# A change to a kernel

A Trainium2 kernel in raw Bass. Each change is traced through the code before it is run; then its result is given, and at the end why.

## The inputs

From the reference program:

~~~python
D_MODEL = 1024
BATCH = 1
SEQ = 1024
DEPTH = 1
N_MIXERS = 2
EPS = 1e-6
ATT_Q_HEADS = 16
ATT_KV_HEADS = 4
ATT_GROUP = ATT_Q_HEADS // ATT_KV_HEADS
ATT_HEAD_DIM = 64
WINDOW = 128
ATT_BLOCK = 128
REL_BUCKETS = 32
REL_MAX_DIST = 128
RET_HEADS = 4
RET_QK_DIM = D_MODEL // RET_HEADS
RET_V_DIM = 2 * RET_QK_DIM
RET_CHUNK = 128
ROPE_BASE = 10000.0
FFN_HIDDEN = -(-8 * D_MODEL // (3 * 256)) * 256
CHUNK = 64
N_MOD = 6
M_HEADS = 4
M_QK_DIM = 128
M_V_DIM = 256
M_QK_WIDTH = M_HEADS * M_QK_DIM
M_V_WIDTH = M_HEADS * M_V_DIM
CONV_WIDTH = 4
A_HEADS = 8
Q_LORA = 384
KV_LORA = 256
QK_NOPE = 128
QK_ROPE = 64
V_HEAD = 128
A_V_WIDTH = A_HEADS * V_HEAD
ROPE_THETA = 10000.0
Q_BLOCK = 128
N_BRANCHES = 2
IN_SIZES = (M_QK_WIDTH, M_QK_WIDTH, M_V_WIDTH, M_V_WIDTH, M_HEADS, M_HEADS,
            Q_LORA, KV_LORA, QK_ROPE, N_BRANCHES * D_MODEL)
D_IN = sum(IN_SIZES)
IN_SPLIT_POINTS = tuple(sum(IN_SIZES[:i + 1]) for i in range(len(IN_SIZES) - 1))
N_GROUPS = 4
def setup_inputs(seed=0):
    out = dict(first_inputs(seed))
    for name, value in second_inputs(seed + 1).items():
        if name != "x":
            out[name + "_2"] = value
    return out
def setup_inputs(seed=0):
    import zlib
    import numpy as np
    out = dict(_drawn_inputs(seed))
    spreads = {}
    factors = {'att_sink': 64.0,
     'mix_norm_pre': 3.931,
     'mix_norm_post': 2.864,
     'ffn_norm_pre': 2.675,
     'ffn_norm_post': 3.423,
     'mod_b_2': 3.458,
     'norm1_g_2': 8.0,
     'conv_b_2': 8.0,
     'igate_b_2': 64.0,
     'fgate_b_2': 7.545,
     'q_norm_g_2': 8.0,
     'kv_norm_g_2': 8.0,
     'w_uq_2': 3.751,
     'norm2_g_2': 5.39,
     'b_group_2': 7.762,
     'b_router_2': 8.0,
     'final_norm_g_2': 7.517}
    for name, (base, spread) in spreads.items():
        noise = np.random.default_rng([zlib.crc32(name.encode()), seed]).standard_normal(out[name].shape)
        drawn = base * np.exp(spread * noise) if base else spread * noise
        out[name] = __import__('jax').numpy.asarray(drawn.astype(out[name].dtype))
    for name, factor in factors.items():
        out[name] = (out[name] * factor).astype(out[name].dtype)
    return out
~~~

## The kernel

This version passes the check below. Parts that the changes do not touch are left out, as marked.

~~~python
from contextlib import ExitStack
import numpy as np
import concourse.bass as bass
from concourse import mybir
F32 = mybir.dt.float32
F32R = mybir.dt.float32r
I32 = mybir.dt.int32
U32 = mybir.dt.uint32
ACT = mybir.ActivationFunctionType
ALU = mybir.AluOpType
AX = mybir.AxisListType
P = 128
D = 1024
KD = D // P
S = 1024
NB = S // P
HALF = 512
EPS = 1e-6
FFN = 2816
KF = FFN // P
KIB = 1024
BASE = 16512
X_AT = BASE
A_AT = X_AT + 32 * KIB
B_AT = A_AT + 64 * KIB
W_AT = B_AT + 64 * KIB
C_AT = W_AT + 24 * KIB
FREE_AT = C_AT + 4 * KIB
# ... lines 29 to 33 left out
        self.psum = ctx.enter_context(nc.psum_tensor("psum", [P, 8, HALF], F32))
# ... lines 35 to 43 left out
    def place(self, name, shape, dt, at):
        return self.nc.alloc_sbuf_tensor_at(name, shape, dt, offset=at)
# ... lines 46 to 56 left out
        hi = self.place(name + "_w_hi", [P, 2, kw], F32R, at)
        lo = self.place(name + "_w_lo", [P, 2, kw], F32R, at + 8 * kw)
# ... lines 59 to 63 left out
class FirstWeights:
    def __init__(self, chip, name, w_dram, kw, hi, lo, raw=None):
        self.chip, self.w_dram, self.hi, self.lo = chip, w_dram, hi, lo
        self.raw = chip.place(name + "_first_raw", [P, kw], F32, FREE_AT + 5 * KIB)[:] if raw is None else raw
        self.arrived, self.hi_made = chip.sem(name + "_arrived"), chip.sem(name + "_first_hi")
# ... lines 69 to 73 left out
    def end_dve(self, dve):
# ... lines 75 to 79 left out
class NextProduct:
    EARLY = 6
    def __init__(self, chip, name, w_dram, w, halves, early=EARLY):
        self.early = early
        self.nc, self.w_dram, self.halves = chip.nc, w_dram, halves
        self.raw, self.hi, self.lo = (t[:, 0, :] for t in w)
        self.arrived, self.hi_made, self.lo_made = (chip.sem(f"{name}_next_{x}") for x in ("arrived", "hi_made", "lo_made"))
    def on_sp(self, sp):
        sp.dma_start(self.raw, self.w_dram[0, :, :]).then_inc(self.arrived, 16)
    def on_act(self, act):
# ... lines 90 to 96 left out
    def on_dve(self, dve):
        self.halves.subtract(dve, range(0, self.early))
class LaterModulation:
    TILES, SPLIT = 8, 5
    def __init__(self, chip, name, w_dram, cond_at, mod_at, places, cols=384, slots=1):
        self.chip, self.w_dram, self.cond_at, self.mod_at, self.COLS, self.slots = chip, w_dram, cond_at, mod_at, cols, slots
# ... lines 103 to 110 left out
    def on_sp(self, sp, j, u):
        t = 2 * j + u
        sp.wait_ge(self.summed, KD * t + KD)
        if self.slots == 2:
            sp.dma_start(self.w[u][:].rearrange("p k n -> p (k n)"),
                         self.w_dram[ds(t), :, :].rearrange("s p n -> p (s n)")).then_inc(self.w_in[u], 16)
            return
        cut = self.SPLIT * self.COLS
        for w, part in zip(self.w, (slice(0, cut), slice(cut, KD * self.COLS))):
            sp.dma_start(w[:].rearrange("p k n -> p (k n)"),
                         self.w_dram[ds(t), :, part].rearrange("s p n -> p (s n)")).then_inc(self.w_in[0], 16)
    def start_sp(self, sp):
        sp.sem_inc(self.summed, KD * self.slots)
    def start_pe(self, pe):
        pe.sem_inc(self.turned, 2)
    def on_dve(self, dve, j, u):
        t = 2 * j + u
        made = KD * t + KD * self.slots
        acc = self.acc[u][:]
        if self.slots == 2:
            dve.wait_ge(self.w_in[u], 16 * j + 16)
        else:
            dve.wait_ge(self.w_in[0], 32 * t + 32)
        dve.wait_ge(self.turned, t + 1)
        for k in range(KD):
            if self.slots == 2:
                w = self.w[u][:, k, :]
            else:
                w = self.w[0][:, k, :] if k < self.SPLIT else self.w[1][:, k - self.SPLIT, :]
            c = self.chip.act_c[:, self.cond_at + k:self.cond_at + k + 1]
            if k == 0:
                dve.tensor_scalar(acc, w, c, None, ALU.mult).then_inc(self.summed, 1)
            else:
                dve.wait_ge(self.summed, made + k)
                dve.scalar_tensor_tensor(acc, w, c, acc, ALU.mult, ALU.add).then_inc(self.summed, 1)
# ... lines 146 to 152 left out
    def on_pe(self, pe, j, u):
# ... lines 154 to 160 left out
    def end_pe(self, pe):
        self.turn(pe, self.TILES - 1, 1)
    def end_dve(self, dve):
# ... lines 164 to 167 left out
def rstd_steps(chip, name, width, n, bank, summed, out):
# ... lines 169 to 171 left out
    def on_dve(dve):
        dve.wait_ge(root, 1)
        nc.vector.reciprocal(out[:], out[:]).then_inc(done, 1)
        dve.wait_ge(done, 1)
    def on_act(act):
# ... lines 177 to 179 left out
def norm_modulate(chip, name, xs, n_k, n, load_x=None, update=None, gain=None, scale_col=None, shift_col=None,
                  hi=None, lo=None, store_x=None, whole=None, beside=None):
    nc = chip.nc
    nh = n // HALF
# ... lines 184 to 187 left out
    coef = chip.place(name + "_coef", [P, KD], F32, FREE_AT + 13 * KIB + 128)
    q = {s: chip.sem(f"{name}_{s}") for s in ("x_sent", "coef", "square", "paired", "used", "summed", "t", "full_a", "full_d",
                                               "hi", "lo")}
    x_in = [chip.sem(f"{name}_x_in{u}") for u in range(4)]
# ... lines 192 to 205 left out
        engine.tensor_tensor(lo[:, k, :], full(k), hi[:, k, :].bitcast(F32), ALU.subtract).then_inc(q["lo"], 1)
# ... lines 207 to 276 left out
                    nc.vector.tensor_copy(coef[:, 0:n_k], gain).then_inc(q["coef"], 1)
# ... lines 278 to 280 left out
                    nc.vector.tensor_tensor(coef[:], chip.mod[:, y_gate[0]:y_gate[0] + KD], y_gate[1], ALU.mult).then_inc(q["coef"], 1)
# ... lines 282 to 321 left out
def gemm(chip, name, w_dram, n_m, n_k, hi, lo, n, banks_read, on_act=None, on_dve=None, on_pool=None,
         on_sp=None, on_pe=None, start=None, end=None, chunks=1, raw_at=None, halves=None, unroll=False, w=None, ahead=None,
         following=None, first_sp=None, second_sp=None):
    nc = chip.nc
    start, end = start or {}, end or {}
    nh = n // HALF
    n_kc = n_k // chunks
    w_raw, w_hi, w_lo = w or chip.weights(name, n_kc * P, raw_at)
    ready = 1 if w else 0
    w_in = [chip.sem(f"{name}_w_in{u}") for u in range(2)]
    hi_made, lo_made, used = chip.sem(name + "_w_hi_made"), chip.sem(name + "_w_lo_made"), chip.sem(name + "_used")
    first_lo = chip.sem(name + "_first_lo")
    per = 2 * chunks
# ... lines 335 to 341 left out
    def pairs(engine, body, unroll=False):
# ... lines 343 to 352 left out
    with nc.Block() as block:
        @block.sync
        def _(sp):
# ... lines 356 to 361 left out
            def load(s, slot):
                sp.wait_ge(hi_made, s + 1)
                sp.wait_ge(lo_made, s + 1)
                sp.dma_start(w_raw[:, slot, :], w_dram[ds(s), :, :].rearrange("m p n -> p (m n)")).then_inc(w_in[slot], 16)
            def body(j, is_last, steps):
                for v in range(steps):
                    load(per * j + v, v % 2)
                    if on_sp and v % chunks == chunks - 1:
                        on_sp(sp, j, v // chunks)
            def loaded_body():
                for v in range(1, per):
# ... lines 373 to 384 stand in the diff
                    body(j, False, per)
                body(n_pairs - 1, True, tail)
            else:
                pairs(sp, body)
            if ahead:
                ahead.end_sp(sp)
            if following:
                sp.wait_ge(hi_made, per * (n_pairs - 1) + tail + 1)
                sp.wait_ge(lo_made, per * (n_pairs - 1) + tail + 1)
# ... lines 394 to 397 left out
        def _(act):
            def split(slot, s, arrived):
                act.wait_ge(w_in[slot], arrived)
                act.wait_ge(used, s + 1)
                nc.scalar.copy(w_hi[:, slot, :], w_raw[:, slot, :]).then_inc(hi_made, 1)
# ... lines 403 to 425 left out
            if ahead:
                act.wait_ge(lo_made, per * (n_pairs - 1) + tail + 2)
# ... lines 428 to 431 left out
        def _(pool):
            if "pool" in start:
                start["pool"](pool)
            def body(j, is_last, steps, first=False):
                for v in range(steps):
# ... lines 437 to 441 left out
                    pool.wait_ge(hi_made, per * j + v + 3)
# ... lines 443 to 461 left out
        def _(dve):
            def split_first():
                dve.wait_ge(hi_made, 3)
                nc.vector.tensor_tensor(w_lo[:, 0, :], w_raw[:, 0, :], w_hi[:, 0, :].bitcast(F32), ALU.subtract).then_inc(first_lo, 1)
# ... lines 466 to 476 left out
            if ahead:
                dve.wait_ge(used, per * (n_pairs - 1) + tail + 1)
                ahead.end_dve(dve)
            if "dve" in end:
                end["dve"](dve)
        @block.tensor
        def _(pe):
            pe.sem_inc(used, 2)
            if "pe" in start:
                start["pe"](pe)
# ... lines 487 to 504 stand in the diff
            if own_first:
                halves.first_pair(pe, w_hi, w_lo, hi, lo, lo_made, used)
                for j in range(1, n_pairs):
                    body(j, j == n_pairs - 1, tail if j == n_pairs - 1 else per)
            elif halves and unroll and chunks > 1:
                for j in range(n_pairs):
                    body(j, j == n_pairs - 1, tail if j == n_pairs - 1 else per, first=j == 0)
            elif halves:
                body(0, False, per, first=True)
                with pe.Fori(1, n_pairs - 1) as j:
                    body(j, False, per)
                body(n_pairs - 1, True, tail)
            else:
                pairs(pe, body, unroll)
            if "pe" in end:
                end["pe"](pe)
# ... lines 521 to 527 stand in the diff
    squared, added, copied, coef_made = (chip.sem(f"{name}_{x}") for x in ("squared", "added", "copied", "coef_made"))
    x_in = chip.sem(name + "_x_in")
    def start_sp(sp):
        sp.sem_inc(copied, 2)
        if beside:
            beside.start_sp(sp)
# ... lines 534 to 536 left out
    def end_dve(dve):
        dve.wait_ge(squared, KD + 1)
# ... lines 539 to 542 left out
    def end_pe(pe):
# ... lines 544 to 547 left out
    def end_act(act):
        if spill is not None:
            for u in range(2):
                act.wait_ge(y_sent[u], 16 * KD // 2)
    def on_pe(pe, j, u):
        if beside:
            beside.on_pe(pe, j, u)
# ... lines 555 to 560 stand in the diff
    def start_act(act):
        if gate_col is not None:
            act.wait_ge(coef_made, 1)
    def on_act(act, j, u, sums, used, done):
        if following and 2 * j + u == KD - 1:
# ... lines 566 to 569 left out
        nc.scalar.activation(sq[u][:], sums, ACT.Square).then_inc(squared, 1)
# ... lines 571 to 574 left out
        else:
            if j >= 1:
                act.wait_ge(y_sent[u], 16 * j)
            nc.scalar.activation(y_ring[u][:], sums, ACT.Identity, scale=coef[:, ds(2 * j + u)]).then_inc(copied, 1)
            act.wait_ge(copied, 2 * j + u + 3)
            act.dma_start(spill[2 * j + u, :, :], y_ring[u][:]).then_inc(y_sent[u], 16)
        if other:
            other.on_act(act, 2 * j + u)
    def start_dve(dve):
        if gate_col is not None:
            nc.vector.tensor_tensor(coef[:], chip.mod[:, gate_col:gate_col + KD], post_gain, ALU.mult).then_inc(coef_made, 1)
        nc.vector.memset(acc[:], 0.0).then_inc(added, 1)
        nc.vector.memset(sq[1][:], 0.0).then_inc(squared, 1)
    def on_dve(dve, j, u, sums, used, done):
        if beside:
            beside.on_dve(nc.vector, j, u)
        if following and 2 * j + u == KD - 1:
            following.on_dve(dve)
        dve.wait_ge(squared, 2 * j + u + 1)
        dve.wait_ge(added, 2 * j + u + 1)
        nc.vector.tensor_tensor(acc[:], acc[:], sq[1 - u][:], ALU.add).then_inc(added, 1)
        if other:
            other.on_dve(dve, 2 * j + u)
    gemm(chip, name, w_dram, KD, n_k, hi, lo, n, lambda pe, j, u: pe.wait_ge(copied, 2 * j + u + 1),
         on_act=on_act, on_dve=on_dve, on_sp=beside and beside.on_sp, on_pe=on_pe,
         start={"act": start_act, "dve": start_dve, "sp": start_sp, "pe": start_pe},
         end={"sp": end_sp, "dve": end_dve, "pe": end_pe, "act": end_act},
         chunks=chunks, raw_at=raw_at, halves=halves, unroll=unroll or other is not None, w=w, following=following, second_sp=second_sp, first_sp=first_sp)
class Sevenths:
    EARLY = 7
# ... lines 605 to 608 left out
        self.chip, self.nc, self.w_dram, self.y, self.y_acc, self.x_dram = chip, chip.nc, w_dram, y, y_acc, x_dram
        self.g_dram, self.m2_dram, self.s0_dram = g_dram, m2_dram, s0_dram
        place = chip.place
# ... lines 612 to 636 left out
        self.coef = place("fi_coef", [P, 2, KD], F32, FREE_AT + 18 * KIB)
        self.sq = two("sq", B_AT + 60 * KIB)
        self.sq_sum = place("fi_sq_sum", [P, HALF], F32, B_AT + 58 * KIB)
        self.w_out = w_out
# ... lines 641 to 671 left out
    def on_sp(self, sp, early):
        q = self.q
        def load_first(j):
            sp.dma_start(self.first_raw[j % 2][:].rearrange("p a n -> p (a n)"), self.w_dram[2 * j, :, :]).then_inc(self.first_in[j % 2], 16)
        def load(j):
            sp.dma_start(self.raw[j % 2][:].rearrange("p m a n -> p m (a n)"),
                         self.w_dram[2 * j:2 * j + 2, :, :].rearrange("m p n -> p m n")).then_inc(self.raw_in[j % 2], 16)
# ... lines 679 to 722 left out
    def on_pe(self, pe):
        q, chip, mm_ = self.q, self.chip, self.nc.tensor.matmul
        def product(name, j, rows=False):
            pe.wait_ge(q["w_lo"], self.number(name, j))
            hi, lo = self.token[name]
            w = self.weight(name, j)[1]
            for k in range(4):
                for p3, (part, a) in enumerate(((0, hi), (0, lo), (1, hi))):
                    if rows and p3 < 2:
                        pe.wait_ge(q[("t_hi", "t_lo")[p3]], 4 * self.FIRST_ORDER.index(name) + k + 1)
                    mm = mm_(self.result(name, j), w[:, part, k * P:(k + 1) * P], a[:, k, :],
                             start=(k == 0 and p3 == 0), stop=(k == 3 and p3 == 2))
            mm.then_inc(q["products"], 1)
# ... lines 736 to 743 left out
        for half in range(2):
# ... lines 745 to 782 left out
    def on_act(self, act, early):
        q, nc, chip = self.q, self.nc, self.chip
# ... lines 785 to 845 left out
        for half in range(2):
# ... lines 847 to 908 left out
    def on_dve(self, dve, early):
        q, v, chip = self.q, self.nc.vector, self.chip
# ... lines 911 to 914 left out
            return v.tensor_tensor(slot[:, 1, :], raw, slot[:, 0, :].bitcast(F32), ALU.subtract).then_inc(q["w_lo"], 1)
# ... lines 916 to 924 left out
        def update(k, half):
# ... lines 926 to 1091 left out
    def run(self, early):
        q = self.q
        with self.nc.Block() as block:
            @block.sync
            def _(sp):
# ... lines 1097 to 1101 left out
                early.load(sp, lambda: sp.wait_ge(early.lo_made, self.EARLY), (4,))
# ... lines 1103 to 1112 left out
class LoadTiles:
    def __init__(self, tiles, free, until):
        self.tiles, self.free, self.until = tiles, free, until
    def on_act(self, act, m):
        if 1 <= m <= len(self.tiles.tiles):
            self.tiles.load(act, lambda: act.wait_ge(self.free, self.until), (m - 1,))
    def on_dve(self, dve, m):
        pass
    def on_pe(self, pe, m):
        pass
class UpdateAndNorm:
    def __init__(self, chip, acc, y_dram, gain, scale_col, shift_col, x_dram):
        self.chip, self.acc, self.y_dram, self.gain, self.scale_col, self.shift_col, self.x_dram = \
            chip, acc, y_dram, gain, scale_col, shift_col, x_dram
        self.rstd = chip.place("un_rstd", [P, HALF], F32, FREE_AT + 2 * KIB)
        self.coef = chip.place("un_coef", [P, KD], F32, FREE_AT + 4 * KIB)
# ... lines 1129 to 1131 left out
        self.y_summed, self.y_root, self.y_inverted, self.y_scaled, self.x_new, self.squared, self.added, self.summed, self.root, \
            self.inverted, self.t_made, self.x_sent, self.x_in = \
            (chip.sem("un_" + s) for s in ("y_summed", "y_root", "y_inverted", "y_scaled", "x_new", "squared", "added", "summed", "root",
                                           "inverted", "t_made", "x_sent", "x_in"))
# ... lines 1136 to 1143 stand in the diff
        act.dma_start(self.ring[k % 2][:], self.y_dram[k, :, :]).then_inc(self.y_in[k % 2], 16)
    def on_act(self, act, m):
        if m == 0:
            act.wait_ge(self.y_summed, 1)
# ... lines 1148 to 1156 left out
        elif m <= 4:
            act.wait_ge(self.x_new, KD)
            if m == 3:
                act.dma_start(self.x_dram[:, :, 0:HALF], self.chip.x[:, :, 0:HALF]).then_inc(self.x_sent, 16)
            for n in (2 * m - 6, 2 * m - 5):
                if n >= 1:
                    act.wait_ge(self.added, 2 * n - 1)
                for u in range(2):
                    act.activation(self.ring[u][:], self.x(2 * n + u), ACT.Square).then_inc(self.squared, 1)
# ... lines 1166 to 1168 left out
    def on_dve(self, dve, m):
# ... lines 1170 to 1174 left out
        elif m <= 2:
            dve.wait_ge(self.y_inverted, 1)
            dve.wait_ge(self.x_in, 16)
# ... lines 1178 to 1184 left out
        elif m <= 4:
            for n in (2 * m - 6, 2 * m - 5):
                dve.wait_ge(self.squared, 2 * n + 2)
# ... lines 1188 to 1206 left out
    def on_pe(self, pe, m):
# ... lines 1208 to 1214 left out
class LastNorm:
# ... lines 1216 to 1220 left out
        self.chip, self.y, self.y_acc, self.gain, self.scale_col, self.shift_col = chip, y, y_acc, gain, scale_col, shift_col
        self.hi, self.lo, self.x_dram = hi, lo, x_dram
# ... lines 1223 to 1226 left out
        self.sq = [chip.place(f"ln_sq{u}", [P, HALF], F32, B_AT + (56 + 2 * u) * KIB) for u in range(4)]
        self.coef = chip.place("ln_coef", [P, KD], F32, FREE_AT + 12 * KIB)
# ... lines 1229 to 1232 left out
    def x(self, k, half=1):
# ... lines 1234 to 1237 left out
        chip, mm_ = self.chip, self.chip.nc.tensor.matmul
# ... lines 1239 to 1262 left out
    def on_act(self, act, split):
        chip = self.chip
# ... lines 1265 to 1274 left out
        for k in range(KD):
# ... lines 1276 to 1278 left out
            act.activation(self.sq[k % 4][:], self.x(k), ACT.Square).then_inc(self.squared, 1)
        act.dma_start(self.x_dram[:, :, HALF:2 * HALF], chip.x[:, :, HALF:2 * HALF]).then_inc(self.x_sent, 16)
# ... lines 1281 to 1292 left out
    def on_dve(self, dve, split_first):
        chip, v = self.chip, self.chip.nc.vector
# ... lines 1295 to 1330 left out
def ffn(chip, w_in_dram, w_out_dram, mod_w_dram, att_y, att_acc, y_dram, x_dram, g_dram, m2_dram, s0_dram):
    w_out = chip.weights_in_turns("ffo", KF // 2 * P, A_AT + 16 * KIB)
# ... lines 1333 to 1335 left out
    gate_up = Sevenths(chip, w_in_dram, w_out_dram, w_out, att_y, att_acc, x_dram, g_dram, m2_dram, s0_dram)
    first = TileHalves(chip, "ff0g", g_dram[0], gate_up.g_sent[0],
                       ((range(0, 3), A_AT + 56 * KIB), (range(3, 7), A_AT), (range(7, 11), A_AT + 8 * KIB), (range(11, 15), X_AT + 16 * KIB),
                        (range(15, 19), A_AT), (range(19, 21), X_AT + 24 * KIB), (range(21, 22), X_AT + 28 * KIB)),
                       g[0][:, :, 0, :], g[0][:, :, 1, :], first=Sevenths.EARLY, between=11)
    gate_up.run(first)
# ... lines 1342 to 1359 stand in the diff
BAND = 3 * P
BIG = -8.0e30
def token_major(chip, pe, a_hi, a_lo, w_hi, w_lo, n_k, width, before, summed, bank=0):
    nc = chip.nc
    for n in range(NB):
# ... lines 1365 to 1371 left out
class BandWeights:
# ... lines 1373 to 1375 left out
        self.nc, self.w_dram = chip.nc, w_dram
        self.raw = chip.place("ba_raw", [P, 2, self.KW], F32, B_AT + 24 * KIB)
        self.hi = [chip.place(f"ba_w_hi{u}", [P, self.KW], F32R, W_AT + 8 * u * KIB) for u in range(2)]
        self.lo = [chip.place(f"ba_w_lo{u}", [P, self.KW], F32R, W_AT + (16 + 4 * u) * KIB) for u in range(2)]
        self.w_in = [chip.sem(f"ba_w_in{u}") for u in range(2)]
        self.hi_made, self.lo_made = chip.sem("ba_hi_made"), chip.sem("ba_lo_made")
    def load(self, sp, s):
        if s >= 2:
            sp.wait_ge(self.lo_made, s - 1)
        sp.dma_start(self.raw[:, s % 2, :], self.w_dram[s, :, :]).then_inc(self.w_in[s % 2], 16)
# ... lines 1386 to 1392 left out
def opening(chip, A, h_hi, h_lo, v, bias, bias_table_dram, weights):
# ... lines 1394 to 1407 left out
    coef = chip.place("op_coef", [P, KD], F32, FREE_AT + 16 * KIB + 128)
# ... lines 1409 to 1420 left out
    x_in, sc_in, sh_in = ([chip.sem(f"op_{n}_in{u}") for u in range(4)] for n in ("x", "sc", "sh"))
    def half(a, n):
# ... lines 1423 to 1425 left out
    with nc.Block() as block:
        @block.sync
        def _(sp):
            sp.dma_start(cond[:], A["conds"]).then_inc(q["cond_in"], 16)
            for u in range(4):
                sp.dma_start(x[:, 2 * u:2 * u + 2, :], A["xT"].rearrange("(k p) t -> p k t", p=P)[:, 2 * u:2 * u + 2, :])\
                    .then_inc(x_in[u], 16)
            sp.dma_start(v_raw[:], A["band_wv"]).then_inc(q["wv_in"], 16)
# ... lines 1434 to 1438 left out
            sp.dma_start(chip.mod_bias[:], A["mod_b"]).then_inc(q["small_in"], 16)
            sp.dma_start(chip.gains[:], A["gains"].rearrange("p (g k) -> p g k", k=KD)).then_inc(q["small_in"], 16)
            sp.dma_start(rel[:], A["rel"]).then_inc(q["tables_in"], 16)
            sp.dma_start(onehot[:], A["onehot"]).then_inc(q["tables_in"], 16)
            sp.dma_start(mask[:], A["outside"]).then_inc(q["tables_in"], 16)
# ... lines 1444 to 1479 left out
            nc.tensor.matmul(chip.psum[0:AH, 4, :], rel[:], onehot[:], start=True, stop=True).then_inc(q["product"], 1)
# ... lines 1481 to 1595 left out
            v_.scalar_tensor_tensor(coef[:], chip.mod[:, SC:SC + KD], 1.0, chip.gains[:, 0, :], ALU.add, ALU.mult).then_inc(q["coef"], 1)
# ... lines 1597 to 1611 left out
def band_attention(chip, weights, sink_dram, h_hi, h_lo, bias, v, y, ahead):
# ... lines 1613 to 1615 left out
    w_hi, w_lo = weights.hi, weights.lo
# ... lines 1617 to 1637 left out
        lo, hi = max(0, n - 1), min(NB, n + 2)
# ... lines 1639 to 1811 left out
    def __init__(self, chip, name, y, hi, lo, n_k, slot=0, first=0, between=None):
        self.between = between
        self.nc, self.y, self.hi, self.lo, self.n_k, self.slot, self.first = chip.nc, y, hi, lo, n_k, slot, first
        self.hi_made, self.lo_made = chip.sem(name + "_hi_made"), chip.sem(name + "_lo_made")
# ... lines 1816 to 1823 left out
    def on_act(self, act, second=None):
# ... lines 1825 to 1830 left out
    def on_dve(self, dve):
        self.subtract(dve, range(self.first, self.n_k))
# ... lines 1833 to 1839 left out
    def on_act(self, act, second=None):
# ... lines 1841 to 1844 left out
    def on_dve(self, dve):
        for step in self.steps:
            step(dve, XH - 1, 1)
        super().on_dve(dve)
class TileHalves(Halves):
    def __init__(self, chip, name, g_dram, sent, groups, hi, lo, first, between):
        super().__init__(chip, name, None, hi, lo, KF, first=first, between=between)
# ... lines 1852 to 1859 left out
    def load(self, engine, wait, groups):
        wait()
        for n in groups:
            tiles = self.tiles[n]
            for k in tiles[-2:]:
                engine.wait_ge(self.sent[k % 2], 16 * (k // 2) + 16)
            engine.dma_start(self.whole[n][:], self.g_dram[tiles[0]:tiles[-1] + 1, :, :].rearrange("k p t -> p k t")).then_inc(self.arrived[n], 16)
# ... lines 1867 to 1882 left out
    sq = {0: chip.place("lat_sq0", [P, S], F32, B_AT + 8 * KIB), 1: chip.place("lat_sq1", [P, S], F32, B_AT + 12 * KIB),
          CQ: sums[0], CQ + 1: chip.place("lat_sq3", [P, S], F32, B_AT + 20 * KIB), CQ + 2: sums[1]}
# ... lines 1885 to 1914 left out
    def on_dve(dve, j, u, sums, used, done):
        v, m = nc.vector, 2 * j + u
        if m == 1:
            dve.wait_ge(q["squared"], 2)
            v.tensor_tensor(sq[0][:], sq[0][:], sq[1][:], ALU.add).then_inc(q["paired"], 1)
        elif m == KEY:
            dve.wait_ge(q["loaded"], 32)
            dve.wait_ge(q["copied"], KEY + 3)
            v.tensor_tensor(turned[:], lat[:, at[KEY], :], table[:], ALU.mult).then_inc(q["made"], 1)
        elif m == GATES:
            weights.split_v_lo(dve)
        elif m == CQ:
            dve.wait_ge(q["root"], 1)
            v.reciprocal(rstd[:], rstd[:]).then_inc(q["rstd"], 1)
            dve.wait_ge(q["rstd"], 1)
            for k in range(KV_K):
                v.tensor_tensor(lat[:, at[k], :], lat[:, at[k], :], rstd[:], ALU.mult).then_inc(q["t"], 1)
            for k in range(KV_K):
                dve.wait_ge(q["t"], k + 1)
                v.tensor_scalar(lat[:, at[k], :], lat[:, at[k], :], chip.gains[:, 6, Q_K + k:Q_K + k + 1], None, ALU.mult)\
                    .then_inc(q["full"], 1)
        elif m == CQ + 1:
            dve.wait_ge(q["folded"], 1)
            key = chip.psum[:, 6:8, :].rearrange("p h t -> p (h t)")
            v.memset(key_lo[0:64, :].bitcast(F32), 0.0)
            v.tensor_copy(key_hi[:], key).then_inc(q["key_made"], 1)
            dve.wait_ge(q["key_made"], 1)
            v.tensor_tensor(key_lo[64:P, :], key[64:P, :], key_hi[64:P, :].bitcast(F32), ALU.subtract)
            dve.wait_ge(q["squared"], 4)
            v.tensor_tensor(sq[CQ][:], sq[CQ][:], sq[CQ + 1][:], ALU.add)
            for k in range(KV_K):
                dve.wait_ge(q["hi"], k + 1)
                v.tensor_tensor(ckv_lo[:, k, :], lat[:, at[k], :], ckv_hi[:, k, :].bitcast(F32), ALU.subtract)
# ... lines 1948 to 1967 left out
    def load(self, sp, first, end):
        sp.dma_start(self.tile[:, first:end, :].bitcast(F32), self.dram[:, first:end, :]).then_inc(self.back, 16)
# ... lines 1970 to 1972 left out
        self.nc, self.w_dram, self.wv_dram = chip.nc, w_dram, wv_dram
        self.raw = chip.place("la_raw", [P, self.WN], F32, W_AT + 12 * KIB)
        self.hi = chip.place("la_w_hi", [P, self.WN], F32R, W_AT + 4 * KIB)
        self.lo = chip.place("la_w_lo", [P, self.WN], F32R, W_AT + 8 * KIB)
# ... lines 1977 to 1979 left out
        self.w_in, self.hi_made, self.lo_made, self.vw_in, self.vw_hi = \
# ... lines 1981 to 1993 left out
    def load(self, sp, h):
        sp.dma_start(self.raw[:], self.w_dram[ds(h), :, :].rearrange("h p n -> p (h n)")).then_inc(self.w_in, 16)
# ... lines 1996 to 1999 left out
        self.chip, self.w_dram, self.table_dram, self.kept = chip, w_dram, table_dram, kept
        width = 4 * Q_K * P
        self.raw = chip.place("tq_raw", [P, width], F32, A_AT + 14 * KIB)
        self.hi = chip.place("tq_w_hi", [P, width], F32R, A_AT + 20 * KIB)
        self.lo = chip.place("tq_w_lo", [P, width], F32R, A_AT + 26 * KIB)
# ... lines 2005 to 2011 left out
        self.w_in, self.w_hi, self.w_lo, self.table_in, self.projected, self.made, self.hi_made, self.lo_made = \
# ... lines 2013 to 2017 left out
    def start_sp(self, sp):
        sp.wait_ge(self.kept.sent, 16)
        sp.dma_start(self.raw[:], self.w_dram).then_inc(self.w_in, 16)
# ... lines 2021 to 2029 left out
    def load(self, sp, h, out, arrived):
        for part in range(self.PARTS):
            sp.dma_start(out[part * 32:(part + 1) * 32, :].bitcast(F32), self.dram[part, ds(32 * h, 32), :]).then_inc(arrived, 16)
# ... lines 2033 to 2081 left out
    w_hi, w_lo, hi_made, lo_made = weights.hi, weights.lo, weights.hi_made, weights.lo_made
# ... lines 2083 to 2379 left out
    def start_sp(self, sp):
        sp.dma_start(self.bias[:], self.bias_dram).then_inc(self.loaded, 16)
# ... lines 2382 to 2407 left out
    def on_dve(self, dve, j, u):
        v, r, step = self.chip.nc.vector, self.r, self.step
        ONE, LI, F, T, B, G, M = self.ONE, self.LI, self.F, self.T, self.B, self.G, self.M
        if (j, u) == (2, 1):
            dve.wait_ge(step, 5)
            v.tensor_scalar(r[:, T, :], r[:, T, :], 1.0, None, ALU.add).then_inc(step, 1)
        elif (j, u) == (4, 1):
            dve.wait_ge(step, 7)
            v.tensor_scalar(r[:, F, :], r[:, F, :], 0.0, None, ALU.min).then_inc(step, 1)
            dve.wait_ge(step, 8)
            v.tensor_tensor(r[:, F, :], r[:, F, :], r[:, G, :], ALU.subtract).then_inc(step, 1)
            dve.wait_ge(step, 9)
            v.tensor_tensor_scan(r[:, B, :], r[:, ONE, :], r[:, F, :], 0.0, ALU.mult, ALU.add).then_inc(step, 1)
        elif (j, u) == (5, 1):
            dve.wait_ge(step, 10)
            v.tensor_tensor(r[:, G, :], r[:, LI, :], r[:, B, :], ALU.subtract).then_inc(step, 1)
            dve.wait_ge(step, 11)
            v.tensor_tensor_scan(r[:, M, :], r[:, ONE, :], r[:, G, :], 0.0, ALU.mult, ALU.max).then_inc(step, 1)
            dve.wait_ge(step, 12)
            v.tensor_tensor(r[:, T, :], r[:, B, :], r[:, M, :], ALU.add).then_inc(step, 1)
        elif (j, u) == (7, 0):
            self.first.on_dve(dve)
# ... lines 2430 to 2447 left out
    def on_sp(self, sp):
        for m in range(2):
            sp.dma_start(self.raw[:, m, :], self.w_dram[m, :, :]).then_inc(self.arrived[m], 16)
# ... lines 2451 to 2454 left out
    def on_dve(self, dve):
        for m in range(2):
            dve.wait_ge(self.hi_made, m + 1)
            self.nc.vector.tensor_tensor(self.lo[:, m, :], self.raw[:, m, :], self.hi[:, m, :].bitcast(F32), ALU.subtract)
def mlstm(chip, first, part_stored, w_dram, wv_dram, conv_dram, rows_dram, g_cols, h_hi, h_lo, y, sums_dram, ahead):
# ... lines 2460 to 2492 left out
    def span(c, j):
        first = max(c * HALF, j * P)
# ... lines 2495 to 2734 left out
def merge(chip, name, w_dram, h, branch, out, part_dram, last, halves, beside=None, w=None, following=None):
# ... lines 2736 to 2740 left out
    def on_act(act, j, u, sums, used, done):
# ... lines 2742 to 2756 left out
    def on_dve(dve, j, u, sums, used, done):
        if u == 0 and following and isinstance(j, int) and j == KD - 1:
            following.on_dve(dve)
        if u == 1:
            dve.wait_ge(used, done)
            dve.wait_ge(th_made, j + 2)
            if last:
                dve.wait_ge(added, j + 1)
            else:
                dve.wait_ge(stored, 16 * j + 16)
            nc.vector.scalar_tensor_tensor(mix[:, 0, :], th[:], 1.0, sums, ALU.add, ALU.mult).then_inc(mixed, 1)
            if last:
                dve.wait_ge(mixed, j + 2)
                dve.wait_ge(part_in, 16 * j + 16)
                nc.vector.tensor_tensor(tile_of(out, j), mix[:, 0, :], part[:], ALU.add).then_inc(added, 1)
        if beside:
            beside.on_dve(dve, j, u)
    def end_dve(dve):
        if beside:
            beside.end_dve(dve)
    def end_pe(pe):
# ... lines 2778 to 2782 left out
    def start_sp(sp):
        sp.sem_inc(mixed, 1)
        sp.sem_inc(th_made, 1)
        if last:
            sp.sem_inc(added, 1)
        if beside:
            beside.start_sp(sp)
        if not last:
            sp.sem_inc(stored, 16)
    def end_sp(sp):
        if beside:
            beside.end_sp(sp)
    gemm(chip, name, w_dram, 2 * KD, KD, (h[0], branch[0]), (h[1], branch[1]), S,
         lambda pe, j, u: pe.wait_ge((th_made, mixed)[u], j + 1), on_act=on_act, on_dve=on_dve,
# ... lines 2797 to 2805 stand in the diff
    x_in = [chip.sem(f"go_x_in{u}") for u in range(2)]
    def start_sp(sp):
# ... lines 2808 to 2818 stand in the diff
        act.wait_ge(added, 2 * j + u + 3)
        act.wait_ge(summed, 2 * j + u + 1)
        nc.scalar.activation(sq[u][:], tile_of(chip.x, 2 * j + u), ACT.Square).then_inc(squared, 1)
    def start_dve(dve):
        nc.vector.memset(acc[:], 0.0).then_inc(halved, 1)
        nc.vector.memset(sq[1][:], 0.0).then_inc(squared, 1)
# ... lines 2825 to 2830 stand in the diff
                                       ALU.mult, ALU.add).then_inc(added, 1)
        dve.wait_ge(squared, 2 * j + u + 1)
# ... lines 2833 to 2839 stand in the diff
N_MORE = (TOPK * S - NE) // P
N_BLK = NE + N_MORE
N_OUT = G + NE
FAR = 1000.0
def norm_route(chip, gain, scale_col, shift_col, wr_dram, br_dram, h, h_tm_dram, x_tm, slot_w, more_rows, token_ids,
               xg, raw, squares, gate_col, gate_r, weights, in_blk, of_blk, go_on):
# ... lines 2846 to 2890 left out
    def half(a, n):
# ... lines 2892 to 3178 left out
def experts_programs(chip, raw, xg, h_tm_dram, sums_dram, more_rows, token_ids, slot_w, weights, in_blk, of_blk, combine):
# ... lines 3180 to 3215 left out
    def on_sp(sp, route):
        sp.wait_ge(route["ids"], 2)
        combine.start_sp(sp)
        for i in range(3, N_BLK + 1):
            if i < N_BLK and order[i] < NE:
                g_free(sp, i)
                raw.load_g(sp, i, order[i])
            if i >= 4 and order[i - 1] < NE:
                d_free(sp, i - 1)
                raw.load_d(sp, i - 1, order[i - 1])
        combine.on_sp(sp)
# ... lines 3227 to 3373 left out
    def on_dve(dve, t_stored):
# ... lines 3375 to 3428 left out
class Combine:
# ... lines 3430 to 3463 left out
    def start_sp(self, sp):
        sp.dma_start(self.fin_r[:], self.final_dram.broadcast_to([P, D])).then_inc(self.fin_in, 16)
    def on_sp(self, sp):
        sp.wait_ge(self.ready, 1)
        for i in (4, 0, 1, 5, 2, 6, 3, 7):
            sp.dma_start(self.tile(i), self.sums_dram[i * P:(i + 1) * P, :]).then_inc(self.e_in[i], 16)
        for n, i in enumerate(self.ORDER):
            sp.wait_ge(self.made, n + 1)
            sp.dma_start(self.out_dram[i * P:(i + 1) * P, :], self.y[:, i, :]).then_inc(self.out_done, 16)
        sp.wait_ge(self.out_done, 16 * NB)
# ... lines 3474 to 3497 left out
    def on_pe(self, pe):
# ... lines 3499 to 3524 left out
    def on_act(self, act):
# ... lines 3526 to 3542 left out
    def on_dve(self, dve, psum_o):
# ... lines 3544 to 3575 left out
def two_blocks(nc, A):
    with ExitStack() as ctx:
# ... lines 3578 to 3580 left out
        x_mid = nc.dram_tensor("x_mid", [P, KD, S], F32).ap()
        part = nc.dram_tensor("merged_part", [KD, P, S], F32).ap()
        decay_rows = nc.dram_tensor("decay_rows", [3, XH, S], F32).ap()
        h_tm = nc.dram_tensor("h_token_major", [S, D], F32).ap()
        sums = nc.dram_tensor("expert_sums", [S, D], F32).ap()
# ... lines 3586 to 3636 left out
        steps, y_made = mlstm(chip, ml_first, part_stored, A["w_ml"], A["w_mlv"], A["conv"], decay_rows, g_cols, h[0], h[1], branch, sums, ahead)
        merged = chip.place("merged", [P, KD, S], F32, X_AT)
        merged_s = pair("merged_s", A_AT)
        go_w = chip.weights("go", KD * P)
        me_s = Halves(chip, "me_s", merged, merged_s[0], merged_s[1], KD, first=NextProduct.EARLY)
# ... lines 3642 to 3648 stand in the diff
        more_rows = chip.place("more_rows", [P, N_MORE], I32, C_AT + 2304)
        slot_w = chip.place("slot_weights", [P, N_BLK], F32, C_AT + 2304 + 64)
        token_ids = chip.place("token_ids", [P, N_BLK], I32, C_AT + 2304 + 256)
        weights = chip.place("route_weights", [P, TOPK, NB], F32, C_AT + 2304 + 448)
# ... lines 3653 to 3751 left out
~~~

## The check

Each version is built for the chip and then run in the instruction-level simulator with its race detector on. The run must end, and the outputs must be finite and agree with the reference within bounds. A version can fail by a data race, a semaphore race, a deadlock, NaN or inf, wrong values, a read of memory that it has not written, or a refusal by the build. The simulator fills memory that was never written with NaN and refuses most reads of bytes that still belong to an earlier tile.

## Change 1, to the kernel above

~~~diff
--- before.py
+++ after.py
@@ -373,12 +373,12 @@
                     load(v, v % 2)
                     if first_sp and v == 1:
                         first_sp(sp)
+                    if second_sp and v == 2:
+                        second_sp(sp)
                     if on_sp and v // chunks == 1 and v % chunks == 0:
                         on_sp(sp, 0, 0)
                 if on_sp:
                     on_sp(sp, 0, 1)
-                if second_sp:
-                    second_sp(sp)
             if ready:
                 loaded_body()
                 with sp.Fori(1, n_pairs - 1) as j:
@@ -487,18 +487,31 @@
             def body(j, is_last, steps, first=False):
                 for v in range(steps):
                     u, c = v // chunks, v % chunks
-                    pe.wait_ge(lo_made, per * j + v + 3)
-                    if c == 0:
-                        banks_read(pe, j, u)
-                    for k in range(n_kc):
-                        for p3, (w, a) in enumerate(((w_hi, hi), (w_hi, lo), (w_lo, hi))):
-                            if first:
+                    def product(k, p3, w, a):
+                        for h in range(nh):
+                            mm = nc.tensor.matmul(chip.psum[:, 2 * u + h, :], w[:, v % 2, k * P:(k + 1) * P],
+                                                  (a[u] if isinstance(a, tuple) else a)[:, c * n_kc + k, h * HALF:(h + 1) * HALF],
+                                                  start=(c == 0 and k == 0 and p3 == 0),
+                                                  stop=(c == chunks - 1 and k == n_kc - 1 and p3 == 2))
+                        return mm
+                    if first:
+                        pe.wait_ge(lo_made, per * j + v + 3)
+                        if c == 0:
+                            banks_read(pe, j, u)
+                        for k in range(n_kc):
+                            for p3, (w, a) in enumerate(((w_hi, hi), (w_hi, lo), (w_lo, hi))):
                                 halves.on_pe(pe, u, c * n_kc + k, p3)
-                            for h in range(nh):
-                                mm = nc.tensor.matmul(chip.psum[:, 2 * u + h, :], w[:, v % 2, k * P:(k + 1) * P],
-                                                      (a[u] if isinstance(a, tuple) else a)[:, c * n_kc + k, h * HALF:(h + 1) * HALF],
-                                                      start=(c == 0 and k == 0 and p3 == 0),
-                                                      stop=(c == chunks - 1 and k == n_kc - 1 and p3 == 2))
+                                mm = product(k, p3, w, a)
+                    else:
+                        pe.wait_ge(hi_made, per * j + v + 3)
+                        if c == 0:
+                            banks_read(pe, j, u)
+                        for k in range(n_kc):
+                            product(k, 0, w_hi, hi)
+                            product(k, 1, w_hi, lo)
+                        pe.wait_ge(lo_made, per * j + v + 3)
+                        for k in range(n_kc):
+                            mm = product(k, 2, w_lo, hi)
                     mm.then_inc(used, 1)
                     if on_pe and c == chunks - 1:
                         on_pe(pe, j, u)
@@ -521,7 +534,7 @@
 def tile_of(t, i):
     return t[:, ds(i), :].rearrange("p m t -> p (m t)")
 def project(chip, name, w_dram, n_k, hi, lo, n, y, acc, post_gain, gate_col, chunks=1, raw_at=None, load_x=None, beside=None, halves=None,
-            spill=None, other=None, w=None, unroll=False, first_sp=None, second_sp=None, following=None):
+            spill=None, other=None, w=None, unroll=False, first_sp=None, second_sp=None, last_sp=None, following=None):
     nc = chip.nc
     sq = [chip.place(f"{name}_sq{u}", [P, n], F32, FREE_AT + (5 + 4 * u) * KIB) for u in range(2)]
     coef = chip.place(name + "_coef", [P, KD], F32, FREE_AT + 13 * KIB + 256)
@@ -555,6 +568,8 @@
         if other:
             other.on_pe(pe, 2 * j + u)
     def end_sp(sp):
+        if last_sp:
+            last_sp(sp)
         if load_x is not None:
             sp.dma_start(chip.x[:], load_x).then_inc(x_in, 16)
             sp.wait_ge(x_in, 16)
@@ -1136,8 +1151,9 @@
         self.y_in = [chip.sem(f"un_y_in{u}") for u in range(2)]
     def x(self, k):
         return self.chip.x[:, k, 0:HALF]
-    def load_x(self, sp):
-        sp.dma_start(self.chip.x[:], self.x_dram).then_inc(self.x_in, 16)
+    def load_x(self, sp, half):
+        part = slice(half * HALF, (half + 1) * HALF)
+        sp.dma_start(self.chip.x[:, :, part], self.x_dram[:, :, part]).then_inc(self.x_in, 16)
     def load_y(self, act, k):
         if k >= 2:
             act.wait_ge(self.y_scaled, k - 1)
@@ -1342,18 +1358,19 @@
     second = TileHalves(chip, "ff1g", g_dram[1], gate_up.g_sent[1],
                         ((range(0, 6), X_AT), (range(6, 11), X_AT + 12 * KIB), (range(11, 16), X_AT + 22 * KIB), (range(16, 22), A_AT)),
                         g[1][:, :, 0, :], g[1][:, :, 1, :], first=SECOND_EARLY, between=SECOND_EARLY + 3)
-    def later(half):
-        return LaterModulation(chip, f"ff{half}m", mod_w_dram[8 * half:8 * half + 8, :, :], KD, (6 + 3 * half) * KD,
-                               (B_AT + 56 * KIB, A_AT + 27 * KIB))
+    later = LaterModulation(chip, "ff0m", mod_w_dram[0:8, :, :], KD, 6 * KD, (B_AT + 56 * KIB, A_AT + 27 * KIB))
     project(chip, "ff0o", w_out_dram, KF, g[0][:, :, 0, :], g[0][:, :, 1, :], HALF, None, acc[0], chip.gains[:, 3, :], 40, chunks=2,
-            beside=later(0), spill=y_dram, halves=first, w=w_out, unroll=True, first_sp=lambda sp: first.load(sp, lambda: None, (6,)),
+            beside=later, spill=y_dram, halves=first, w=w_out, unroll=True, first_sp=lambda sp: first.load(sp, lambda: None, (6,)),
             other=LoadTiles(second, first.lo_made, KF), following=NextProduct(chip, "ff1o", w_out_dram, w_out, second, SECOND_EARLY))
     update = UpdateAndNorm(chip, acc[0], y_dram, chip.gains[:, 4, :], 56, 48, x_dram)
     def load_x(sp):
         sp.wait_ge(second.lo_made, KF)
-        update.load_x(sp)
+        update.load_x(sp, 0)
+    def load_rest(sp):
+        update.load_x(sp, 1)
+        sp.wait_ge(update.x_in, 32)
     project(chip, "ff1o", w_out_dram, KF, g[1][:, :, 0, :], g[1][:, :, 1, :], HALF, y, acc[1], chip.gains[:, 3, :], 40, chunks=2,
-            beside=later(1), other=update, halves=second, w=w_out, unroll=True, second_sp=load_x)
+            other=update, halves=second, w=w_out, unroll=True, second_sp=load_x, last_sp=load_rest)
     return y, acc[1]
 AH, AG, DH = 16, 4, 64
 HPG = AH // AG
@@ -2797,9 +2814,9 @@
          start={"dve": start_dve, "sp": start_sp}, end={"sp": end_sp, "dve": end_dve, "pe": end_pe},
          halves=halves, unroll=beside is not None, w=w, following=following)
     return stored
-def gated_output(chip, w_dram, hi, lo, gate_col, load_x, halves, w):
+def gated_output(chip, w_dram, hi, lo, gate_col, load_x, halves, w, beside):
     nc = chip.nc
-    coef = chip.place("go_coef", [P, KD], F32, FREE_AT)
+    coef = chip.place("go_coef", [P, KD], F32, FREE_AT + 3 * KIB + 512)
     acc = chip.place("go_acc", [P, S], F32, FREE_AT + 4 * KIB)
     sq = [chip.place(f"go_sq{u}", [P, S], F32, FREE_AT + (8 + 4 * u) * KIB) for u in range(2)]
     halved, added, squared, summed = (chip.sem("go_" + x) for x in ("halved", "added", "squared", "summed"))
@@ -2808,11 +2825,13 @@
         sp.sem_inc(added, 2)
         for u in range(2):
             sp.sem_inc(x_in[u], 16)
+        beside.start_sp(sp)
     def on_sp(sp, j, u):
         m = 2 * j + u
         sp.wait_ge(halves.lo_made, m + 1)
         sp.wait_ge(x_in[u], 16 * j + 16)
         sp.dma_start(tile_of(chip.x, m), load_x[:, ds(m), :].rearrange("p m t -> p (m t)")).then_inc(x_in[u], 16)
+        beside.on_sp(sp, j, u)
     def start_act(act):
         act.sem_inc(summed, 1)
     def on_act(act, j, u, sums, used, done):
@@ -2825,6 +2844,7 @@
         nc.vector.tensor_scalar(coef[:], chip.mod[:, gate_col:gate_col + KD], 0.5, None, ALU.mult).then_inc(halved, 1)
         dve.wait_ge(halved, 2)
     def on_dve(dve, j, u, sums, used, done):
+        beside.on_dve(nc.vector, j, u)
         dve.wait_ge(used, done)
         dve.wait_ge(x_in[u], 16 * j + 32)
         nc.vector.scalar_tensor_tensor(tile_of(chip.x, 2 * j + u), sums, coef[:, ds(2 * j + u)], tile_of(chip.x, 2 * j + u),
@@ -2833,7 +2853,8 @@
         dve.wait_ge(summed, 2 * j + u + 1)
         nc.vector.tensor_tensor(acc[:], acc[:], sq[1 - u][:], ALU.add).then_inc(summed, 1)
     gemm(chip, "go", w_dram, KD, KD, hi, lo, S, lambda pe, j, u: pe.wait_ge(added, 2 * j + u + 1),
-         on_act=on_act, on_dve=on_dve, on_sp=on_sp, start={"act": start_act, "dve": start_dve, "sp": start_sp}, halves=halves, w=w)
+         on_act=on_act, on_dve=on_dve, on_sp=on_sp, start={"act": start_act, "dve": start_dve, "sp": start_sp, "pe": beside.start_pe},
+         end={"dve": beside.end_dve, "pe": beside.end_pe}, on_pe=beside.on_pe, halves=halves, w=w)
     return acc, sq[1]
 G, EPG, TOPK, DE = 4, 8, 2, 256
 NE = G * EPG
@@ -3642,7 +3663,8 @@
         merge(chip, "gm", A["w_merge_m"], h, branch_s, merged, part, last=True,
               halves=LateHalves(chip, "ml_s", branch, branch_s[0], branch_s[1], KD, steps, y_made, slot=1), w=gm_w,
               following=NextProduct(chip, "go", A["w_out"], go_w, me_s))
-        squares = gated_output(chip, A["w_out"], merged_s[0], merged_s[1], 64, x_mid, halves=me_s, w=go_w)
+        squares = gated_output(chip, A["w_out"], merged_s[0], merged_s[1], 64, x_mid, halves=me_s, w=go_w,
+                               beside=LaterModulation(chip, "gom", A["mod_w2"][8:16, :, :], KD, 9 * KD, (B_AT, B_AT + 12 * KIB), slots=2))
         chip.renew_semaphores()
         whole = chip.place("h3", [P, KD, S], F32, B_AT)
         x_tm = chip.place("x_tm", [P, NB, D], F32, A_AT)
~~~

### Trace

1. Hunks in order.
- gemm SP: `second_sp` moves from the end of `loaded_body` to `v == 2`.
- gemm PE: outside `first`, the wait on `lo_made` splits into `hi_made`, then `lo_made` before the `w_lo` products. It touches w_hi/w_lo slots and PSUM banks 0 to 3.
- project: new `last_sp`, run in `end_sp`.
- UpdateAndNorm: `load_x` takes a half; `x_in` reaches 16, then 32.
- ffn: ff1m modulation is removed from ff1o; `load_x` and `load_rest` are wired in.
- gated_output: `beside` with hooks on SP, DVE and PE; `coef` moves to FREE_AT + 3.5 KiB.
- two_blocks: "gom" modulation, slots=2, at B_AT and B_AT + 12 KiB.

2. Does `hi_made >= per*j+v+3` mean that w_hi of this step is written? ACT's `split` ends with `.then_inc(hi_made, 1)`. `load` for step s waits `hi_made, s + 1`, meaning step s-2 is split, so split s brings the count to s+3. Pool's existing `pool.wait_ge(hi_made, per * j + v + 3)` uses the same number. Step 4 waits for 7, step 9 for 12, step 15 for 18. The number fits.

3. Can w_hi be overwritten while PE reads it? ACT waits `used, s + 1`. PE starts with `sem_inc(used, 2)`, and step s-2 makes it s+1. The increment sits on the last `w_lo` matmul, and MATMULs complete in program order (the Trainium skill, "TensorE: Matmul & The Clock Gate"). Both w slots are therefore free before reuse. Pool's w_lo write for step s waits for `hi_made` s+3, which follows ACT's wait on `used`; w_lo is protected too.

4. Are the start and stop flags still right in the new order? Each bank gets k=0, p3=0 first, with start when c is 0. The remaining hi*hi and hi*lo products follow, then all w_lo*hi products. Stop falls on c=chunks-1, k=n_kc-1, p3=2, the last matmul. For chunks=2 the second chunk has no start and accumulates. Each half h has its own bank, 2u+h, so one start does not clear another group's bits.

5. Do the names resolve? `w` becomes a local of `body` through the for target, but the else branch names only `w_hi`, `w_lo`, `hi` and `lo`. `product` takes `w` and `a` as parameters, and the tuple case `a[u]` is preserved. `mm` is assigned in the last loop. Both waits accept an expression in a Fori register, as the old one did.

6. Could the activation halves be unready now that `lo_made` is no longer waited on first? The whole first pair, both u, goes through `halves.on_pe` or `halves.first_pair`, covering all k. Later pairs read operands already awaited by PE. The bank release stays before the first matmul through `banks_read`, so the earlier start cannot overwrite an unread sum.

7. `second_sp` at v=2 in ff1o: is there a cycle? SP issues load(1), load(2), then waits `second.lo_made, KF` = 22. Steps 0 and 1 together need all 22 tiles and weight slots 0 and 1, already loaded or issued. The tile groups were loaded by LoadTiles in ff0o for m=1 to 4. Load(3) is needed only by step 3. Nothing printed makes the 22 subtractions depend on load(3), so SP proceeds.

8. What does `load_x(sp, 0)` overwrite? X_AT holds raw tiles 0 to 15, 32 KiB. `lo_made` at 22 means that the subtractions have read them, and each follows its hi copy. The first reader of the new half is DVE, after `dve.wait_ge(self.x_in, 16)`. Squares, store and `x(k)` use columns 0:HALF only.

9. The second half arrives by `load_rest` on the same `x_in`. Can DVE's wait for 16 be met by a mixture of the two DMAs? The Trainium skill's page on DMA warns of exactly this mix. SP reaches `end_sp` only after load(15), which waits `hi_made` 16, hence the split of step 13, hence `used` 14 and step 11. ACT at m=3 executes `act.wait_ge(self.x_new, KD)`, which comes after DVE's `x_in` wait at m<=2. Split 13 needs product 5, so it belongs after ACT's m=3 and m=4 work in a loop looking ahead by two slots. The ACT loop itself is left out; on that reading the second DMA is issued after the 16 wait passed.

10. DRAM and SBUF of `load_rest`: it reads x_dram columns HALF onward while m=3 stores columns 0:HALF, so they are disjoint. It writes upper columns, which nobody in ff1o reads. `sp.wait_ge(update.x_in, 32)` finishes it before LastNorm reads `x(k, half=1)`.

11. Does anything miss the removed ff1m? It wrote mod columns 72 to 95 (9*KD plus 24). UpdateAndNorm uses 56 and 48, and gated_output uses 64. The "gom" object writes the same columns from mod_w2[8:16] before norm_route. With beside=None, `beside and beside.on_sp` gives None, and the visible hooks test `if beside`.

12. gom memory: w[u] is [128, 8, 384] F32, 12,288 bytes, so B_AT to B_AT + 24 KiB. Go reads merged_s at A_AT, weights at W_AT and x at X_AT; h3 takes B_AT only afterwards. The two accumulators need 1,536 bytes each; their offset is left out. The move of `coef` to 3,584 keeps it below go_acc at 4,096 and above a 3,072-byte pair at FREE_AT. The turn's PSUM bank is left out too; go uses banks 0 to 3, and the printed lines do not show it.

13. gom counts: `start_sp` adds 16 to summed. SP t=0 waits for 8, t=1 for 16, t=2 for 24, which DVE reaches after t=0. T=7 waits for 64, i.e. after t=5, the last user of slot 1. DVE at t=0, k=1 waits for 17, t=7 starts from 72. w_in[u] waits 16j+16, one DMA in flight per semaphore. `turned` starts at 2 and DVE waits t+1, so acc of t-2 has been turned.

14. Is there a cycle among SP, DVE and PE in go? SP at m waits for DVE's modulation m-2, which follows product m-3. Its weights were issued earlier, as was its x tile. In `on_sp` the x DMA comes before `beside.on_sp`, so DVE's `x_in[u]` wait for m never depends on modulation of m. PE's turn waits for a DVE sum that needs only an earlier product. The chain always steps backward.

15. Go uses Fori for the middle pairs. `ds(t)` in the weight load and arithmetic waits accept a register, and the slots=2 branch compares only k and slots. `on_pe` and the bias addition are left out. All operands are SBUF F32 with a [P,1] scalar, legal on VectorE.

16. No failure is established. The riskiest new access is the half load of x over the raw tiles, closed by `sp.wait_ge(second.lo_made, KF)`. Residual doubt is in omitted lines: the turn's bank, the accumulator offset, `on_pe` under Fori and the semaphore total. The forecast is a pass.

Verdict before the run: it passes the check (chance of passing: 77 in 100).

### Result

The version failed with a semaphore race.

~~~text
SemaphoreRace: Activation (I-11400) increments semaphore 201:ff1o_squared from 1 to 2 and is not ordered after DVE (I-11609)'s wait for it >= 1, which can be met by DVE (I-11607) (incremented it to 1) and also by this update: on hardware the wait may pass after either.
~~~

## Trying a fix

DVE I-11607 is the `sq[1]` memset in `start_dve` of `project`, taking `ff1o_squared` to 1. DVE I-11609 is the `squared >= 1` wait at j=0, u=0. Activation I-11400 is the first `ACT.Square`, 1 to 2. `start_act` waits only for `coef_made`, whose increment precedes both memsets, so nothing printed orders the Square after the `sq[1]` memset or that wait. Removing `beside=later(1)` set it off. One repair is to order the Square after the increment counted. `start_act` is the place: it already waits there for the preceding DVE instruction. `gated_output` needs nothing, since its Square waits for `added` from a later DVE instruction.

~~~diff
--- before.py
+++ after.py
@@ -577,4 +577,5 @@
         if gate_col is not None:
             act.wait_ge(coef_made, 1)
+        act.wait_ge(squared, 1)
     def on_act(act, j, u, sums, used, done):
         if following and 2 * j + u == KD - 1:
~~~

ACT now passes a wait met only by the memset before any Square, so every Square is ordered after the increment that DVE's first wait counts. The memsets directly follow the `coef` product already awaited at this place, so no cycle is expected, and no count or space changes. The remaining risk is a second race that this one hid, such as the two halves sharing `x_in`, or the modulation now beside the gated output. A pass is more likely than not. Chance of passing: 77 in 100.

The patched version passed the check.

The pass bears out that the first Square lacked an order behind the memset's increment. It cures that; the patched version was not run on a chip. That removing `beside=later(1)` set the race off is inferred: the same diff moved `second_sp` and split PE's wait, and no run separated these edits. Every `project` call now holds ACT at its start for `squared`, including `ff0o`, which still has `beside`. The change itself stays whole.

## Why change 1 failed

The rule that decides the case is that of a wait for at least a count: an increment it did not count is safe when ordered after the wait, or after the increments that the wait counted. Without either, the first Square alone could meet DVE's wait, leaving the zeros for `sq[1 - u]` unproved.

Before the change, `beside.on_dve` at t=0 raised `summed` from 8 to 9 at k=0 and waited for 9 at k=1. That completion wait stood on DVE between the memset and the `squared` wait, and `ff0o` still has it.

The Trainium skill's page on VectorE says that a same-engine read after write without a semaphore can be stale, and that one intervening VectorE instruction removes this. Harm on a chip is not settled.

The trace in hindsight. Step 11 stopped short: "Does anything miss the removed ff1m?" was answered only with mod columns and with `if beside` tests, as if a removed helper took away data but no ordering. Step 13 counted the waits inside `LaterModulation.on_dve` for gom, but no step asked which of them ff1o had lost, nor who increments `squared`. Step 9 asked the mixed-increment question for `x_in` but not for `squared` in the same call. The printed lines of `project` let `added` be raised by DVE alone, but `squared` by DVE and ACT. Steps 2, 3, 8 and 13 recount to the same numbers. Step 16's forecast of a pass was false for this version, and its residual doubts left `squared` out; the patched version passed.

To carry over. When a change removes a helper's hook from an engine's program, list the waits that go with it, and for each wait for at least a count on a semaphore with more than one source of increments check that every increment the wait does not count is ordered after the wait, or after the increments that it counts, or that a completion wait standing earlier on the same engine already covers the increments that meet it.
